# A change to a kernel

A Trainium2 kernel in raw Bass. Each change is traced through the code before it is run; then its result is given, and at the end why.

## The inputs

From the reference program:

~~~python
D_MODEL = 1024
BATCH = 1
SEQ = 512
DEPTH = 1
DEC_BATCH = 8
DEC_SEQ = 1
PAST_LEN = 1024
PAGE_SIZE = 128
HEAD_DIM = 64
POOL_WINDOWS = (2, 4, 8, 16)
POOL_WIDTH = D_MODEL // 4
POOL_GROUP = POOL_WIDTH // len(POOL_WINDOWS)
POOL_STATE = max(POOL_WINDOWS) - 1
NSA_WIDTH = D_MODEL // 2
NSA_HEADS = NSA_WIDTH // HEAD_DIM
NSA_KV_HEADS = 2
NSA_REP = NSA_HEADS // NSA_KV_HEADS
N_BRANCH = 3
CMP_BLOCK = 32
CMP_STRIDE = 16
CMP_HIDDEN = 2 * HEAD_DIM
SEL_BLOCK = 64
SEL_TOPK = 16
CMP_PER_SEL = SEL_BLOCK // CMP_STRIDE
WINDOW = 512
FORCE_BONUS = 1000.0
MEM_LEN = 256
MEM_WIDTH = D_MODEL - POOL_WIDTH - NSA_WIDTH
MEM_HEADS = 4
MEM_HEAD_DIM = MEM_WIDTH // MEM_HEADS
ROPE_DIM = HEAD_DIM // 4
ROPE_THETA = 500000.0
N_EXPERT_GROUPS = 4
EXPERTS_PER_GROUP = 8
TOP_K_INNER = 2
EXPERT_FF = 512
Q_BLOCK = 128
N_KV_SLOTS = 4
NSA_KV_WIDTH = N_BRANCH * 2 * NSA_KV_HEADS * HEAD_DIM
GATE_WIDTH = NSA_HEADS * N_BRANCH
EPS = 1e-6
~~~

The reference program's inputs, by name, type and shape:

~~~text
x_prompt: float32 [1, 512, 1024]
x_sample: float32 [8, 1, 1024]
cache_kv: float32 [1, 80, 128, 4, 2, 64]
cache_win: float32 [1, 8, 512, 2, 2, 64]
state_pool: float32 [1, 8, 15, 256]
cache_mem_kv: float32 [1, 8, 256, 2, 4, 64]
page_table: int32 [8, 8]
mem_prompt: float32 [1, 256, 1024]
g_attn: float32 [1, 1024]
w_in: float32 [1, 1024, 1816]
g_q: float32 [1, 64]
g_k: float32 [1, 3, 64]
pe_cmp: float32 [1, 2, 32, 64]
w_cmp1: float32 [1, 2, 2048, 128]
w_cmp2: float32 [1, 2, 128, 64]
w_pool: float32 [1, 4, 64, 64]
s_pool: float32 [1, 256]
g_mem: float32 [1, 1024]
w_mem_kv: float32 [1, 1024, 512]
g_mq: float32 [1, 64]
g_mk: float32 [1, 64]
g_mix: float32 [1, 1024]
w_out: float32 [1, 1024, 1024]
g_ffn: float32 [1, 1024]
w_router1: float32 [1, 1024, 4]
b_router1: float32 [1, 4]
w_router2: float32 [1, 1024, 4, 8]
b_router2: float32 [1, 4, 8]
w_gate: float32 [1, 4, 8, 1024, 512]
w_up: float32 [1, 4, 8, 1024, 512]
w_down: float32 [1, 4, 8, 512, 1024]
~~~

## The kernel

This version passes the check below. Parts that the changes do not touch are left out, as marked.

~~~python
from contextlib import ExitStack
import concourse.bass as bass
from concourse import mybir
F32 = mybir.dt.float32
BF16 = mybir.dt.bfloat16
I32 = mybir.dt.int32
U32 = mybir.dt.uint32
ALU = mybir.AluOpType
ACT = mybir.ActivationFunctionType
AX = mybir.AxisListType
P = 128
D = 1024
KD = D // P
# ... lines 14 to 41 left out
NEXP = 32
FF = 512
KF = FF // P
CAP = 64
# ... lines 46 to 48 left out
QMAX = (NTOK - 1) // CAP
UNIT = KD * FF
# ... lines 51 to 66 left out
C_EI = C_E8 + 8
C_TOK = C_EI + 64
C_CAP = C_TOK + TILES + 1
# ... lines 70 to 102 left out
        before = ((tout + P - tin < win) & (tout + P - tin > 0)) / np.float32(win)
# ... lines 104 to 133 left out
    def then(self, ins):
        self.n += 1
        ins.then_inc(self.sem, 1)
        self.eng.wait_ge(self.sem, self.n)
class Kernel:
# ... lines 139 to 142 left out
    def sb(self, name, shape, dt=F32, stack=None):
        return (stack or self.stack).enter_context(self.nc.sbuf_tensor(name, shape, dt))
    def sem(self, name, stack):
        self.n_sems += 1
        s = self.nc.alloc_semaphore(f"{name}_{self.n_sems}")
# ... lines 148 to 150 left out
    def close(self, stage):
        stage.close()
        self.nc.clear_and_free_semaphores(self.stage_sems)
        self.nc.all_engine_barrier()
        self.stage_sems = []
# ... lines 156 to 163 left out
    def project(self):
        nc, I, O = self.nc, self.ins, self.outs
        st = ExitStack()
# ... lines 167 to 181 left out
        S = lambda n: self.sem(n, st)
        consts_in, gains_in, head_in, win_in, wmem_in = S("consts_in"), S("gains_in"), S("head_in"), S("win_in"), S("wmem_in")
        x_in = [S(f"x_in{j}") for j in range(3)]
        dve_step = S("dve_step")
        xn_ready, xT_in_psum, xT_ready, z_in_psum, z_ready = (S(n) for n in (
            "xn_ready", "xT_in_psum", "xT_ready", "z_in_psum", "z_ready"))
        ms_ready, rms_ready, sq_ready, gms_ready, grms_ready, z_done, stored = (S(n) for n in (
# ... lines 189 to 254 left out
        def gpsimd(pool):
            pool.wait_ge(win_in, 64)
            src = I["cache_win"].rearrange("(b n) c -> b (n c)", b=NB)
            dst = O["win_s"].rearrange("(b n) c -> b (n c)", b=NB)
            w = (T - 1) * 256
            pool.dma_start(dst[:, 0:w].rearrange("b (a n) -> b a n", a=7), src[:, 256:256 + w].rearrange("b (a n) -> b a n", a=7)).then_inc(self.moved, 16)
            src = I["state_pool"].rearrange("(b n) c -> b (n c)", b=NB)
            dst = O["pool_s"].rearrange("(b n) c -> b (n c)", b=NB)
            pool.dma_start(dst[:, 0:(STATE - 1) * 256], src[:, 256:STATE * 256]).then_inc(self.moved, 16)
# ... lines 264 to 316 left out
        def scalar(act):
            def root(t):
                act.wait_ge(ms_ready, t + 1)
                nc.scalar.activation(stat[0:rows[t], t, 2:3], stat[0:rows[t], t, 1:2], ACT.Sqrt).then_inc(rms_ready, 1)
            def roots(t):
                n = groups(t)[1]
                act.wait_ge(gms_ready, t + 1)
                nc.scalar.activation(gstat[0:rows[t], t, 0:n], gstat[0:rows[t], t, 0:n], ACT.Sqrt).then_inc(grms_ready, 1)
            def take_x(t):
                act.wait_ge(xT_in_psum, t + 1)
                if t >= 2:
                    act.wait_ge(z_in_psum, done(t - 1))
                nc.scalar.copy(xT[:, t % 2, :, 0:rows[t]], pt[:, :, 0:rows[t]]).then_inc(xT_ready, 1)
            root(0)
            root(1)
            take_x(0)
            for t in range(n_items):
                r = rows[t]
                if t + 1 < n_items:
                    take_x(t + 1)
                if t + 2 < n_items:
                    root(t + 2)
                for a in range(chunks[t]):
                    act.wait_ge(z_in_psum, done(t) + a + 1)
                    dst = memz[:, t, :] if t < first else z[0:r, t - first, a * ZC:(a + 1) * ZC]
                    nc.scalar.copy(dst, in_psum(t, a)).then_inc(z_ready, 1)
                act.wait_ge(z_ready, done(t + 1))
                at, n = groups(t)
                if t >= 2:
                    act.wait_ge(z_done, t - 1)
                nc.scalar.activation(junk[0:r, t % 2, 0:n * HD], zt(t)[0:r, at:at + n * HD], ACT.Square).then_inc(sq_ready, 1)
                roots(t)
        def tensor(pe):
            def turn(t):
                r = rows[t]
                pe.wait_ge(xn_ready, t + 1)
                if t >= 1:
                    pe.wait_ge(xT_ready, t)
                for k in range(KD):
                    ins = nc.tensor.transpose(pt[:, k, 0:r], xn[0:r, t % 2, k:D:KD], self.c(C_ID, r, r))
                ins.then_inc(xT_in_psum, 1)
            def bank_free(t, a):
                if t == first and a < 2:
                    pe.wait_ge(z_ready, a + 1)
                if t > first:
                    pe.wait_ge(z_ready, done(t - 1) + a + 1)
            def product(t, a, k):
                r = rows[t]
                rhs = w_in[k][:, a * ZC:(a + 1) * ZC] if t >= first else w_mem[:, k, :]
                ins = nc.tensor.matmul(in_psum(t, a), xT[:, t % 2, k, 0:r], rhs, start=(k == 0), stop=(k == KD - 1))
                if k == KD - 1:
                    ins.then_inc(z_in_psum, 1)
            pe.wait_ge(consts_in, 16)
            turn(0)
            for t in range(n_items):
                if t + 1 < n_items:
                    turn(t + 1)
                pe.wait_ge(xT_ready, t + 1)
                if t == 0:
                    pe.wait_ge(wmem_in, 16)
                if t == first or t == sample:
                    for a in range(4):
                        bank_free(t, a)
                    for k in range(KD):
                        if t == first and k % 2 == 0:
                            pe.wait_ge(win_in, 16 * (k // 2 + 1))
                        for a in range(4):
                            product(t, a, k)
                else:
                    for a in range(chunks[t]):
                        bank_free(t, a)
                        for k in range(KD):
                            product(t, a, k)
        st.close()
# ... lines 391 to 406 left out
    def stream(self):
        nc, I, O = self.nc, self.ins, self.outs
        st = ExitStack()
        S = lambda n: self.sem(n, st)
# ... lines 411 to 413 left out
        xk, KsT, KwT, KmT, gxk, _, xv, gxv, _, Q, Qm, w2, w2pad, imp, scb, sst, kTn, gat, g64, hbias, zb, _, winK, memK = self.front_parts(
# ... lines 415 to 429 left out
        wk_in, mk_in = ([S(f"{n}_in{j}") for j in range(2)] for n in ("wk", "mk"))
        v_in, w_in_, zeroed, steps_d, vs_ready, xt_cleared, pe_ready = (S(n) for n in (
            "v_in", "cmp_w_in", "zeroed", "stream_dve", "vs_ready", "xt_cleared", "pe_ready"))
        small_in_psum, q_ready, turned, out_a, out_d, sorted_ = (S(n) for n in (
            "small_in_psum", "q_ready", "turned", "out_a", "out_d", "sorted"))
        hid_in_psum, hx_ready, he_ready, gel_ready, kc_in_psum, vc_in_psum, kc_ready, vc_ready = (S(n) for n in (
            "hid_in_psum", "hx_ready", "he_ready", "gel_ready", "kc_in_psum", "vc_in_psum", "kc_ready", "vc_ready"))
        gate_out, gate_in, gclamp, gexp, gsig = (S(n) for n in ("gate_out", "gate_in", "gclamp", "gexp", "gsig"))
        scored, cs_in_psum, ec, pc, imp_in_psum, es, ps_ready, pT_in_psum, pT_ready, o_in_psum, oT_ready, os_in_psum = (S(n) for n in (
            "scored", "cs_in_psum", "ec", "pc", "imp_in_psum", "es", "ps_ready", "pT_in_psum", "pT_ready", "o_in_psum", "oT_ready", "os_in_psum"))
        ps, z = self.ps, self.z
# ... lines 441 to 452 left out
        def half_free(eng, i):
            eng.wait_ge(sorted_, i + 1)
            eng.wait_ge(vs_ready, sum(s < NB for s, _ in HALVES[:i + 1]))
# ... lines 456 to 599 left out
        def sync(sp):
            sp.wait_ge(self.turned_x, N_ITEMS)
            sp.dma_start(w2[:, :, :], I["w_cmp2"].rearrange("q p n -> p q n")).then_inc(w_in_, 16)
            for i in range(4, len(HALVES)):
                half_free(sp, i - 4)
                if HALVES[i][0] == NB:
                    sp.wait_ge(self.stored, 16 * (2 + 4 * TILES + 5 + 1))
                self.load_half(sp, i)
            srcw = I["cache_win"].rearrange("(b p j) c -> b p j c", b=NB, j=4)
            srcm = I["cache_mem"].rearrange("(b p j) c -> b p j c", b=NB, j=2)
            for b in range(NB):
                sp.dma_start(Vw[:, b, :, :], srcw[b, :, :, 128:256]).then_inc(v_in, 16)
            for u in range(2):
                half_free(sp, len(HALVES) - 2 + u)
                for b in range(4):
                    sp.dma_start(Vm[u][:, b, :, :], srcm[4 * u + b, :, :, 256:512]).then_inc(v_in, 16)
# ... lines 616 to 875 left out
        st.close()
        return sync, gpsimd, vector, scalar, tensor
    def project_and_stream(self, st):
        project, stream = self.project(), self.stream()
        block = st.enter_context(self.nc.Block("project_and_stream"))
        @block.vector
        def _(dve):
            project[2](dve)
            stream[2](dve)
        @block.sync
        def _(sp):
            project[0](sp)
            stream[0](sp)
        @block.gpsimd
        def _(pool):
            project[1](pool)
            stream[1](pool)
        @block.scalar
        def _(act):
            project[3](act)
            stream[3](act)
        @block.tensor
        def _(pe):
            project[4](pe)
            stream[4](pe)
        self.close(st)
# ... lines 902 to 927 left out
        I = self.ins
# ... lines 929 to 939 left out
    def attend(self):
        nc, I, O = self.nc, self.ins, self.outs
        st = ExitStack()
        S = lambda n: self.sem(n, st)
        ps, z = self.ps, self.z
# ... lines 945 to 958 left out
        (mz_in, gclamp, gexp, steps, turned, out_a, out_d) = (S(n) for n in (
            "mz_in", "gate_clamped", "gate_exp", "attend_dve", "qk_turned", "qk_out_a", "qk_out_d"))
        (scores, peaks, exps, factors, weighed, weighed_d, p_turned, p_turned_d, pT_a, pT_d, valued, o_out) = (S(n) for n in (
            "scores", "peaks", "exps", "factors", "weighed", "weighed_d", "p_turned", "p_turned_d", "pT_a", "pT_d", "valued", "o_out"))
        (r_in_psum, rT_a, rT_d, y_in_psum, y_out, y_squared, s_in_psum, os_out, rs_out, ys_in_psum, ys_out) = (S(n) for n in (
            "r_in_psum", "rT_a", "rT_d", "y_in_psum", "y_out", "y_squared", "s_in_psum", "os_out", "rs_out", "ys_in_psum", "ys_out"))
        (squared, ssq_in_psum, ms_ready, root_ready, normed) = (S(n) for n in (
# ... lines 966 to 994 left out
        before_u = {u: last_of[(t - (1 if kind in ("sel", "win") else 2), kind)] for u, (t, kind, _) in enumerate(units) if t >= (1 if kind in ("sel", "win") else 2)}
# ... lines 996 to 1011 left out
        def sync(sp):
            sp.dma_start(self.bands, I["bands"]).then_inc(self.bands_in, 16)
            for j in range(2):
                sp.dma_start(mz[:, j, :], O["mem_p"][j * P:(j + 1) * P, :]).then_inc(mz_in, 16)
            self.load_mix(sp)
        def gpsimd(pool):
            def square(a):
                pool.wait_ge(ssq_in_psum, a + 1)
                if a == 0:
                    pool.wait_ge(os_out, 1)
                    pool.wait_ge(ys_out, 1)
                    nc.gpsimd.tensor_tensor(sqT[:, :, 0:NB], mT[:, :, T:NTOK], mT[:, :, T:NTOK], ALU.mult).then_inc(squared, 1)
                else:
                    t = a - 1
                    pool.wait_ge(o_out, t + 1)
                    m = mT[:, 2:KD, t * P:t * P + P]
                    nc.gpsimd.tensor_tensor(sqT[:, 2:KD, :], m, m, ALU.mult).then_inc(squared, 1)
            for v in range(NV):
                if v == 5:
                    square(0)
                for t in after_end(2, v):
                    square(t + 1)
            square(TILES)
        def tensor(pe):
            for n, (srcs, _) in enumerate(pre):
# ... lines 1037 to 1405 left out
        return st, (sync, gpsimd, vector, scalar, tensor)
    def mix(self):
        nc, I, O = self.nc, self.ins, self.outs
        st = ExitStack()
        S = lambda n: self.sem(n, st)
        ps = self.ps
        NT = TILES + 1
        mT, w_out, w_router, rows_g = self.mT, self.w_out, self.w_router, self.rows_g
        wout_in, x_in = self.wout_in, self.x4_in
        valued, p_turned, o_out, normed, NV = self.attend_sems
        h = xin = self.rows4
        hn = self.area[:, 0:2 * D].rearrange("p (j n) -> p j n", j=2)
        hT = self.area[:, 2 * D:4 * D].rearrange("p (j k t) -> p j k t", j=2, k=KD)
        spread = self.sqT.rearrange("p k n -> p (k n)")
        room, at = self.front[:, 4 * D + KD * NTOK:], 0
        lg, ro, both, prod, hot_tok, hot_w, slot_hot = (room[:, sum(ROUTE[:j]):sum(ROUTE[:j + 1])] for j in range(7))
        lg = lg.rearrange("p (t n) -> p t n", t=NT)
        ro = ro.rearrange("p (t n) -> p t n", t=NT)
        both = both.rearrange("p (t e) -> p t e", t=NT)
        prod, hot_tok, hot_w = (a.rearrange("p (t k e) -> p t k e", t=NT, k=2) for a in (prod, hot_tok, hot_w))
        slot_hot = slot_hot.rearrange("p (n s) -> p n s", s=CAP)
        one, total, rank, pw, row = self.kept()
# ... lines 1428 to 1433 stand in the diff
         l_out, lclear, lexp, hg_ready, pair_ready, cnt_in_psum, tot_in_psum, h_read, h_copied, hot_ready, hot_w_ready, table_in_psum, w_table_in_psum, table_ready) = (S(n) for n in names)
        gf, br = rows_g[:, 0:D], rows_g[:, D + 256:]
        many = prod[0:1, :, :, :].rearrange("p t k e -> p (t k e)")[:, 0:NEXP * QMAX]
        def sync(sp):
            sp.wait_ge(valued, NV)
            for i in range(2, NT):
                t = OUT_ORDER[i]
                sp.dma_start(xin[i][0:ROWS[t], :], I["x"][t * P:t * P + ROWS[t], :]).then_inc(x_in[i], 16)
            between = [(6, 7), (0, 1), (2,), (10,), (3,)]
            for i, t in enumerate(OUT_ORDER):
                r = ROWS[t]
                if i == 2:
                    sp.wait_ge(normed, TILES + 1)
                if i == 3:
                    sp.wait_ge(stored[1], 32)
                if i == NT - 1:
                    sp.wait_ge(h_in_psum, hcount[i])
                for u in between[i]:
                    self.load_unit(sp, u)
                sp.wait_ge(hn_ready, i + 1)
                sp.dma_start(self.hn_dram[t * P:t * P + r, :], hn[0:r, i % 2, :]).then_inc(stored[i % 2], 16)
                sp.dma_start(O["y"][t * P:t * P + r, :], h[i][0:r, :]).then_inc(stored[i % 2], 16)
            for u in (4, 9):
                self.load_unit(sp, u)
# ... lines 1458 to 1466 stand in the diff
            nc.gpsimd.memset(lg[:, :, :], 0.0).then_inc(cleared, 1)
            pool.wait_ge(table_ready, 1)
            pool.wait_ge(stored[0], 32 * ((NT + 1) // 2))
            pool.wait_ge(stored[1], 32 * (NT // 2))
# ... lines 1471 to 1476 stand in the diff
                t = OUT_ORDER[i]
                r, b = ROWS[t], 2 * (i % 2)
                pe.wait_ge(normed, i + 2)
                if i == 0:
                    pe.wait_ge(wout_in, 64)
                if i >= 2:
                    pe.wait_ge(h_read, i - 1)
                m = mT[:, :, t * P:t * P + r]
                if t < TILES:
                    for a in cols:
                        for k in range(KD):
                            ins = nc.tensor.matmul(ps[0:r, b + a, :], m[:, k, :], w_out[:, k, 512 * a:512 * a + 512], start=(k == 0), stop=(k == KD - 1))
                    ins.then_inc(h_in_psum, 1)
                else:
                    for k in range(KD):
                        for a in range(4):
                            ins = nc.tensor.matmul(ps[32 * a:32 * a + r, b, 0:256], m[:, k, :], w_out[:, k, 256 * a:256 * a + 256], start=(k == 0), stop=(k == KD - 1))
                            if k == KD - 1:
                                ins.then_inc(h_in_psum, 1)
# ... lines 1496 to 1514 left out
            def stay_awake(n):
                for _ in range(n):
# ... lines 1517 to 1555 left out
        def scalar(act):
            def route(i):
                r = ROWS[OUT_ORDER[i]]
                act.wait_ge(hT_in_psum, i + 1)
                if i >= 2:
                    act.wait_ge(l_in_psum, i - 1)
                nc.scalar.copy(hT[:, i % 2, :, 0:r], ps[:, 4:6, :].rearrange("p a (k t) -> p (a k) t", t=P)[:, :, 0:r]).then_inc(hT_ready, 1)
            for i, t in enumerate(OUT_ORDER):
                r = ROWS[t]
                if t == TILES:
                    act.wait_ge(h_in_psum, hcount[i])
                    for a in range(4):
                        ins = nc.scalar.copy(spread[0:r, 256 * a:256 * a + 256], ps[32 * a:32 * a + r, 2 * (i % 2), 0:256])
                    ins.then_inc(h_copied, 1)
                if i >= 1:
                    route(i - 1)
                act.wait_ge(hms, i + 1)
                nc.scalar.activation(sq[0:r, 1:2], sq[0:r, 0:1], ACT.Sqrt).then_inc(hroot, 1)
            route(NT - 1)
            act.wait_ge(lclear, 1)
            nc.scalar.activation(ro[:, :, 0:5], ro[:, :, 0:5], ACT.Exp).then_inc(lexp, 1)
        def vector(dve, late_scales):
# ... lines 1578 to 1666 left out
            ch.then(nc.vector.tensor_tensor(prod, one, each(ps[:, 7, 0:NT * NEXP].rearrange("p (t e) -> p t e", t=NT).unsqueeze(2)), ALU.mult))
            ch.then(nc.vector.tensor_reduce(rank, prod3, AX.X, ALU.add))
            nc.vector.tensor_tensor(slot_hot, rank.unsqueeze(2).broadcast_to([P, 2 * NT, CAP]),
                                    self.c(C_EI, CAP).unsqueeze(1).broadcast_to([P, 2 * NT, CAP]), ALU.is_equal).then_inc(hot_ready, 1)
            dve.wait_ge(lexp, 1)
            ch.then(nc.vector.tensor_reduce(f(54, 1), f(0, 4), AX.X, ALU.add))
            ch.then(nc.vector.tensor_scalar(f(55, 1), f(4, 1), 1.0, None, ALU.add))
            ch.then(nc.vector.tensor_tensor(f(54, 1), f(54, 1), f(55, 1), ALU.mult))
            ch.then(nc.vector.reciprocal(pw[:, :, 0:1], f(54, 1)))
            ch.then(nc.vector.tensor_tensor(pw[:, :, 1:2], pw[:, :, 0:1], f(4, 1), ALU.mult))
            nc.vector.tensor_tensor(hot_w, one, each(pw.unsqueeze(3)), ALU.mult).then_inc(hot_w_ready, 1)
            dve.wait_ge(table_in_psum, 1)
            ch.then(nc.vector.tensor_scalar(row, ps[:, 0, 0:NEXP], float(FAR), self.c(C_LAST, 1), ALU.add, ALU.min))
            for a in range(2):
                half = slice(CAP * a, CAP * a + CAP)
                ins = nc.vector.tensor_copy(self.pairs[half, :], row[half, a:NEXP:2])
            ins.then_inc(table_ready, 1)
            nc.vector.tensor_scalar(self.halves[:, 0:NEXP], row, 2.0, self.c(C_HALF, 1), ALU.mult, ALU.add)
            dve.wait_ge(tot_in_psum, 1)
            ch.then(nc.vector.tensor_copy(total, ps[:, 6, 64:64 + NEXP]))
# ... lines 1687 to 1721 stand in the diff
        return self.units[u % RING][h].rearrange("p (j d) -> p j d", d=D)
    def load_unit(self, sp, u, parts=(0, 1)):
        n, m = u // 3, u % 3
        if m < 2:
            src = self.ins[("w_gate", "w_up")[m]].rearrange("(e p k) f -> e p k f", p=P, k=KD)[n]
            for j in parts:
                sp.dma_start(self.gate_or_up(u, j), src[:, 4 * j:4 * j + 4, :]).then_inc(self.unit_in[j][u % RING], 16)
        else:
            src = self.ins["w_down"].rearrange("(e h p j) d -> e p h j d", h=2, p=P, j=KF // 2)[n]
            for j in parts:
                sp.dma_start(self.down_half(u, j), src[:, j, :, :]).then_inc(self.unit_in[j][u % RING], 16)
    def gather(self, pool, p):
        pool.indirect_dma_start(out=self.xg[:, p % 2, :], out_offset=None, in_=self.hn_dram,
                                in_offset=bass.IndirectOffsetOnAxis(ap=self.pairs[:, p:p + 1].bitcast(U32), axis=0),
                                bounds_check=NTOK - 1, oob_is_err=False).then_inc(self.xg_in[p % 2], 16)
    def experts(self):
        nc, I, O = self.nc, self.ins, self.outs
        st = ExitStack()
        S = lambda n: self.sem(n, st)
        ps, xg, xg_in, unit_in = self.ps, self.xg, self.xg_in, self.unit_in
        FH = FF // 2
        _, _, xT, gc, hh, yb = self.front_parts((UNIT, UNIT, 4 * KD * CAP, 2 * FH, 2 * FH, D))
# ... lines 1744 to 1747 left out
        (x_turned, xT_ready, gate_done, up_done, ge_ready, hh_ready, h_turned, hT_ready, y_in_psum, y_copied, y_out, steps) = (
            S(n) for n in ("x_turned", "xTe_ready", "gate_done", "up_done", "ge_ready", "hh_ready",
                           "h_turned", "hTe_ready", "ye_in_psum", "y_copied", "y_out", "experts_dve"))
        rows = O["y"].rearrange("n (a d) -> (n a) d", a=2)
        NU = 3 * NEXP
        first_half = S("first_half")
        uses = [(0, 0), (0, 1)] + [(n + d, m) for n in range(NEXP) for d, m in ((1, 0), (1, 1), (0, 2)) if n + d < NEXP]
        place = {3 * n + m: i for i, (n, m) in enumerate(uses)}
        (tile_free, o_w_in, o_xg_in, o_x_turned, o_xT, o_gate_up, o_ge, o_a1, o_hh, o_h_turned, o_hT, o_y_psum, o_y_ready, o_y_out) = (
            S(n) for n in ("tile_free", "o_w_in", "o_xg_in", "o_x_turned", "o_xT", "o_gate_up", "o_ge", "o_a1",
                           "o_hh", "o_h_turned", "o_hT", "o_y_psum", "o_y_ready", "o_y_out"))
        o_hot_ready, o_table_in_psum, o_tables_ready = (S(n) for n in ("o_hot_ready", "o_table_in_psum", "o_tables_ready"))
        NT = TILES + 1
        o_sizes = [2 * NT * NEXP, 2 * NT * CAP, 4 * NT * NOVER, NEXP * QMAX, 3 * NEXP, 60, NOVER, NOVER * NEXP]
        o_prod, o_slot_hot, o_tile_hot, o_many, o_scan, o_place, o_row, o_last = (self.w_b[:, sum(o_sizes[:j]):sum(o_sizes[:j + 1])] for j in range(8))
        o_slot_hot = o_slot_hot.rearrange("p (n s) -> p n s", s=CAP)
        o_tile_hot = o_tile_hot.rearrange("p (n m s) -> p n m s", m=2, s=NOVER)
        o_x = xT[:, 0, 0:4, :].rearrange("p k s -> p (k s)").rearrange("p (k s) -> p k s", s=CAP)
        def needed(eng):
            return eng.If(eng.value_load(self.n_over[0:1, 0:1], min_val=0, max_val=NOVER) > 0)
        def scatter(pool, n, slot, sem):
# ... lines 1769 to 1777 stand in the diff
                n, m = (u - RING) // 3, (u - RING) % 3
                sp.wait_ge(first_half, place[u - RING] + 1)
                self.load_unit(sp, u, (0,))
                sp.wait_ge((gate_done, up_done, y_in_psum)[m], 2 * n + 2)
                self.load_unit(sp, u, (1,))
            with needed(sp):
                sp.wait_ge(y_in_psum, 2 * NEXP)
                vg, vu = (I[w].rearrange("(e p k) f -> e p k f", p=P, k=KD) for w in ("w_gate", "w_up"))
                vd = I["w_down"].rearrange("(e h p j) d -> e p h j d", h=2, p=P, j=KF // 2)
                with sp.Fori(0, NOVER) as j:
                    sp.wait_ge(tile_free, j + 1)
                    e = sp.value_load(self.over_e[0:1, bass.ds(j, 1)], min_val=0, max_val=NEXP - 1)
# ... lines 1790 to 1797 stand in the diff
                if n % 2 == 0 and n // 2 + 3 < NEXP // 2:
                    pool.wait_ge(x_turned, n + 4)
                    self.gather(pool, n // 2 + 3)
                pool.wait_ge(y_copied, n + 1)
                if n >= 1:
                    pool.wait_ge(y_out, 16 * n)
                scatter(pool, n, n % 2, y_out)
            pool.wait_ge(self.moved, 32)
            pool.wait_ge(y_out, 16 * NEXP)
            with needed(pool):
                pool.wait_ge(x_turned, NEXP)
                pool.wait_ge(y_copied, NEXP)
                pool.wait_ge(o_tables_ready, 1)
                pool.sem_inc(tile_free, 1)
                for j in range(NOVER):
                    n = NEXP + j
                    pool.indirect_dma_start(out=xg[0:CAP, 0, :], out_offset=None, in_=self.hn_dram,
                                            in_offset=bass.IndirectOffsetOnAxis(ap=self.over_rows[:, j:j + 1].bitcast(U32), axis=0),
                                            bounds_check=NTOK - 1, oob_is_err=False).then_inc(o_xg_in, 16)
                    pool.wait_ge(o_y_ready, j + 1)
# ... lines 1818 to 1825 stand in the diff
                for k in range(chunks):
                    dst, src = ps[:, out, m * k:m * k + m], rows[:, k:w:chunks]
                    if k == 0:
                        ins = nc.tensor.matmul(dst, src, ident, start=True, stop=True)
                    else:
                        ins = nc.tensor.transpose(dst, src, ident)
                return ins
            def arrived(u, half):
                pe.wait_ge(unit_in[half][u % RING], 16 * (u // RING + 1))
            def gate_up(n):
                pe.wait_ge(xT_ready, n // 2 * 2 + 2)
                slot = n % 2
                for m, bank, done in ((0, slot, gate_done), (1, 2 + slot, up_done)):
                    w = [self.gate_or_up(3 * n + m, j) for j in range(2)]
                    for k in range(KD):
                        if k % 4 == 0:
                            arrived(3 * n + m, k // 4)
                        for h in range(2):
                            ins = nc.tensor.matmul(ps[h * CAP:h * CAP + CAP, bank, 0:FH], xT[:, n // 2 % 2, k, CAP * slot:CAP * slot + CAP], w[k // 4][:, k % 4, h * FH:h * FH + FH],
                                                   start=(k == 0), stop=(k == KD - 1))
# ... lines 1846 to 1886 left out
            with needed(pe):
# ... lines 1888 to 1892 left out
                        ins = nc.tensor.matmul(ps[CAP * a:CAP * a + CAP, 0, 0:2 * NOVER], o_slot_hot[0:r, n, :], o_tile_hot[0:r, n, :, :].rearrange("p m s -> p (m s)"),
                                               start=(n == 0), stop=(n == 2 * NT - 1))
                ins.then_inc(o_table_in_psum, 1)
                with pe.Fori(0, NOVER) as j:
                    pe.wait_ge(o_xg_in, j * 16 + 16)
                    turn(4, xg[0:CAP, 0, :], KD).then_inc(o_x_turned, 1)
                    pe.wait_ge(o_xT, j + 1)
                    pe.wait_ge(o_w_in, j * 48 + 48)
                    for u in range(2):
                        for k in range(KD):
                            for h in range(2):
                                ins = nc.tensor.matmul(ps[h * CAP:h * CAP + CAP, 2 * u, 0:FH], o_x[:, k, :], self.gate_or_up(u, k // 4)[:, k % 4, h * FH:h * FH + FH],
                                                       start=(k == 0), stop=(k == KD - 1))
                    ins.then_inc(o_gate_up, 1)
                    pe.wait_ge(o_hh, j + 1)
                    turn(5, hh[:, 0, :], KF // 2).then_inc(o_h_turned, 1)
                    pe.wait_ge(o_hT, j + 1)
                    for k in range(KF):
                        h, i = k // (KF // 2), k % (KF // 2)
                        for a in range(2):
# ... lines 1913 to 1920 stand in the diff
                nc.vector.tensor_copy(xT[:, p % 2, 4 * half:4 * half + 4, :].rearrange("p k s -> p (k s)"), ps[:, 4, :]).then_inc(xT_ready, 1)
            def act_fn(n):
                slot = n % 2
                g, u = ps[0:2 * CAP, slot, 0:FH], ps[0:2 * CAP, 2 + slot, 0:FH]
                dve.wait_ge(ge_ready, n + 1)
                ch.then(nc.vector.scalar_tensor_tensor(gc[:, slot, :], gc[:, slot, :], 1.0, g, ALU.add, ALU.mult))
                dve.wait_ge(up_done, n * 2 + 2)
                nc.vector.tensor_tensor(hh[:, slot, :], gc[:, slot, :], u, ALU.mult).then_inc(hh_ready, 1)
            def take_h(n):
                dve.wait_ge(h_turned, n + 1)
                nc.vector.tensor_copy(hT[:, :, :].rearrange("p k s -> p (k s)"), ps[:, 5, 0:KF * CAP]).then_inc(hT_ready, 1)
            take_x(0, 0)
            take_x(0, 1)
            for n in range(NEXP):
                act_fn(n)
                if n + 2 < NEXP:
                    take_x(n // 2 + 1, n % 2)
                take_h(n)
            with needed(dve):
                dve.wait_ge(y_in_psum, 2 * NEXP)
                one, total, rank, pw, _ = self.kept()
# ... lines 1942 to 1944 left out
                experts, steps_of = self.c(C_EI, NEXP), self.c(C_CAP, QMAX)
# ... lines 1946 to 1975 left out
                ch.then(nc.vector.tensor_tensor(hot, tile.unsqueeze(2).broadcast_to([P, 2 * NT, NOVER]),
                                                self.c(C_EI + 1, NOVER).unsqueeze(1).broadcast_to([P, 2 * NT, NOVER]), ALU.is_equal))
                ch.then(nc.vector.tensor_tensor(weighted, hot, pw.rearrange("p t k -> p (t k)").unsqueeze(2).broadcast_to([P, 2 * NT, NOVER]), ALU.mult))
                for k in range(2):
                    ins = nc.vector.scalar_tensor_tensor(hot[:, k:2 * NT:2, :], self.c(C_TOK, NT).unsqueeze(2).broadcast_to([P, NT, NOVER]), -float(FAR), hot[:, k:2 * NT:2, :], ALU.add, ALU.mult)
                ins.then_inc(o_hot_ready, 1)
                dve.wait_ge(o_table_in_psum, 1)
                ch.then(nc.vector.tensor_scalar(o_row, ps[:, 0, 0:NOVER], float(FAR), self.c(C_LAST, 1), ALU.add, ALU.min))
                nc.vector.tensor_copy(self.over_rows[:, :], o_row[0:CAP, :])
                nc.vector.tensor_scalar(self.halves[:, NEXP:NTILE], o_row, 2.0, self.c(C_HALF, 1), ALU.mult, ALU.add)
                nc.vector.tensor_scalar(self.slot_w[:, NEXP:NTILE], ps[:, 0, NOVER:2 * NOVER], 0.5, None, ALU.mult).then_inc(o_tables_ready, 1)
                with dve.Fori(0, NOVER) as j:
                    g, u, v = ps[:, 0, 0:FH], ps[:, 2, 0:FH], gc[:, 0, :]
                    dve.wait_ge(o_x_turned, j + 1)
                    nc.vector.tensor_copy(o_x.rearrange("p k s -> p (k s)"), ps[:, 4, 0:KD * CAP]).then_inc(o_xT, 1)
                    dve.wait_ge(o_gate_up, j + 1)
                    dve.wait_ge(o_ge, j + 1)
                    nc.vector.scalar_tensor_tensor(v, v, 1.0, g, ALU.add, ALU.mult).then_inc(o_a1, 1)
                    dve.wait_ge(o_a1, j + 1)
# ... lines 1995 to 2002 stand in the diff
                    act.wait_ge(hh_ready, n - 1)
                nc.scalar.activation(gc[:, n % 2, :], ps[0:2 * CAP, n % 2, 0:FH], ACT.Tanh, scale=0.5).then_inc(ge_ready, 1)
            def take_y(n):
                act.wait_ge(y_in_psum, n * 2 + 2)
                if n >= 2:
                    act.wait_ge(y_out, 16 * (n - 1))
                nc.scalar.activation(yb[:, n % 2, :], ps[0:2 * CAP, 6 + n % 2, :], ACT.Copy, scale=self.slot_w[:, n:n + 1]).then_inc(y_copied, 1)
            tanh(0)
            for n in range(1, NEXP):
                tanh(n)
                take_y(n - 1)
            take_y(NEXP - 1)
            with needed(act):
                act.wait_ge(y_out, 16 * NEXP)
                with act.Fori(0, NOVER) as j:
                    act.wait_ge(o_gate_up, j + 1)
# ... lines 2019 to 2025 stand in the diff
        with self.stack:
            self.moved = self.sem("moved", self.stack)
            self.pages = sb("pages", [1, NB * NB], I32)
            self.pe_pos = sb("pe_pos", [P, 2, 16])
            self.w_a = sb("w_a", [P, 3 * KD * FF])
            self.w_b = sb("w_b", [P, 3 * KD * FF])
            self.raw = self.w_a[:, 0:8192].rearrange("p (s a b c) -> p s a b c", s=4, a=2, b=2)
            self.w1 = self.w_a[:, 8192:12288].rearrange("p (q l n) -> p q l n", q=2, l=16)
            self.kv_in = [self.sem(f"kv_in{j}", self.stack) for j in range(4)]
            self.unit_in = [[self.sem(f"unit_in{j}_{h}", self.stack) for j in range(RING)] for h in range(2)]
            self.xg_in = [self.sem(f"xg_in{j}", self.stack) for j in range(2)]
            self.pages_in, self.w1_in = self.sem("pages_in", self.stack), self.sem("w1_in", self.stack)
            self.ps = self.stack.enter_context(nc.psum_tensor("ps", [P, 8, 512], F32))
            self.pz = self.ps[:, 0:4, :]
            self.pt = self.ps[:, 4:6, :].rearrange("p a (k t) -> p (a k) t", t=P)
            self.gate_dram = nc.dram_tensor("gate_dram", [NB, 24], F32).ap()
            self.hn_dram = nc.dram_tensor("hn_dram", [NTOK, D], F32).ap()
            self.consts = sb("consts", [P, CW])
            self.pairs = sb("pairs", [P, NEXP // 2], I32)
            self.over_rows = sb("over_rows", [CAP, NOVER], I32)
            self.halves = sb("halves", [P, NTILE], I32)
            self.slot_w = sb("slot_w", [P, NTILE])
            self.xg = sb("xg", [P, 2, D])
            self.over_e = sb("over_e", [1, NOVER], I32)
            self.n_over = sb("n_over", [1, 1], I32)
            self.spare = sb("spare", [P, NSEQ * 192 + 768])
            self.os_buf = self.spare[:, NSEQ * 192:]
            self.o_s = self.os_buf[0:NB, :]
            self.kcv = self.spare[:, 0:NSEQ * 192]
            self.kcT = self.kcv[:, 0:NSEQ * 64].rearrange("p (s n) -> p s n", s=NSEQ)
            self.vc = self.kcv[0:64, NSEQ * 64:].rearrange("p (s n) -> p s n", s=NSEQ)
            room = sb("room", [P, FRONT + (TILES + 1) * ZW])
            self.front = room[:, 0:FRONT]
            self.z = room[:, FRONT:].rearrange("p (t c) -> p t c", c=ZW)
            halves = lambda a: [a[:, 0:HALF], a[:, HALF:UNIT]]
            late = 2 * UNIT + PARTS
            self.units = [halves(w[:, UNIT * j:UNIT * j + UNIT]) for w in (self.w_a, self.w_b) for j in range(3)]
# ... lines 2063 to 2070 stand in the diff
    from concourse.bass_utils import run_bass_kernel_spmd
    f = {k: np.asarray(v) for k, v in inputs.items()}
    heads = [g * R + r for r in range(R) for g in range(G)]
    col = lambda base, unit, order: [base + o * unit + j for o in order for j in range(unit)]
    kv = 768
    order = (list(range(256)) + col(256, HD, heads)
             + [kv + ((br * 2 + 0) * G + g) * HD + j for br in range(3) for g in range(G) for j in range(HD)]
             + list(range(1560, 1816))
             + [kv + ((br * 2 + 1) * G + g) * HD + j for br in range(3) for g in range(G) for j in range(HD)]
             + [1536 + h * 3 + br for br in range(3) for h in heads])
    mixed = list(range(256)) + col(256, HD, heads) + list(range(768, 1024))
    arrays = {
        "consts": constants()[0], "bands": constants()[1],
        "x": np.concatenate([f["x_prompt"][0], f["x_sample"][:, 0]], 0),
        "mem": f["mem_prompt"][0],
        "w_in": f["w_in"][0][:, order],
        "w_mem": f["w_mem_kv"][0],
        "g_rows": np.concatenate([f["g_attn"], f["g_mem"]], 0),
        "g_head": np.concatenate([np.tile(f["g_q"][0], H), np.repeat(f["g_k"][0][:, None], G, 1).reshape(-1),
                                  np.tile(f["g_mq"][0], MH), np.tile(f["g_mk"][0], MH)]),
# ... lines 2091 to 2120 left out
~~~

## The check

Each version is built for the chip and then run in the instruction-level simulator with its race detector on. The run must end, and the outputs must be finite and agree with the reference within bounds. A version can fail by a data race, a semaphore race, a deadlock, NaN or inf, wrong values, a read of memory that it has not written, or a refusal by the build. The simulator fills memory that was never written with NaN and refuses most reads of bytes that still belong to an earlier tile.

## Change 1, to the kernel above

~~~diff
--- before.py
+++ after.py
@@ -1428,6 +1428,7 @@
         sq = self.sq
         hcount = [sum(4 if t == TILES else 1 + (t == OUT_ORDER[-1]) for t in OUT_ORDER[:i + 1]) for i in range(NT)]
         stored = [S(f"h_stored{j}") for j in range(2)]
+        asked = S("first_gathers_asked")
         names = ("mix_dve", "cleared", "h_in_psum", "hms", "hroot", "hn_ready", "hT_in_psum", "hT_ready", "l_in_psum",
                  "l_out", "lclear", "lexp", "hg_ready", "pair_ready", "cnt_in_psum", "tot_in_psum", "h_read", "h_copied", "hot_ready", "hot_w_ready", "table_in_psum", "w_table_in_psum", "table_ready")
         (steps, cleared, h_in_psum, hms, hroot, hn_ready, hT_in_psum, hT_ready, l_in_psum,
@@ -1458,9 +1459,10 @@
             sp.wait_ge(stored[0], 32 * ((NT + 1) // 2))
             sp.wait_ge(stored[1], 32 * (NT // 2))
             sp.wait_ge(l_in_psum, NT)
-            self.load_unit(sp, 8)
             sp.wait_ge(l_out, NT)
-            self.load_unit(sp, 5)
+            sp.wait_ge(asked, 1)
+            for u in (5, 8):
+                self.load_unit(sp, u)
         def gpsimd(pool):
             pool.wait_ge(valued, NV)
             nc.gpsimd.memset(both[:, :, :], 0.0).then_inc(cleared, 1)
@@ -1471,6 +1473,7 @@
             pool.wait_ge(l_in_psum, NT)
             for p in range(2):
                 self.gather(pool, p)
+            pool.sem_inc(asked, 1)
         def tensor(pe, last_ssq):
             ident = lambda n: self.consts[0:n, C_ID:C_ID + n]
             def out_proj(i, cols=(0, 1)):
@@ -1687,35 +1690,42 @@
             ch.then(nc.vector.tensor_tensor(many.rearrange("p (e q) -> p e q", q=QMAX), total[0:1, :].unsqueeze(2).broadcast_to([1, NEXP, QMAX]),
                                             self.c(C_CAP, QMAX, 1).unsqueeze(1).broadcast_to([1, NEXP, QMAX]), ALU.is_gt))
             ch.then(nc.vector.tensor_reduce(f(60, 1)[0:1, 0, :], many, AX.X, ALU.add))
-            nc.vector.tensor_copy(self.n_over[:, :], f(60, 1)[0:1, 0, :])
+            ch.then(nc.vector.tensor_copy(self.n_over[:, :], f(60, 1)[0:1, 0, :]))
             dve.wait_ge(w_table_in_psum, 1)
-            nc.vector.tensor_scalar(self.slot_w[:, 0:NEXP], ps[:, 1, 0:NEXP], 0.5, None, ALU.mult)
+            ch.then(nc.vector.tensor_scalar(self.slot_w[:, 0:NEXP], ps[:, 1, 0:NEXP], 0.5, None, ALU.mult))
         return st, (sync, gpsimd, vector, scalar, tensor)
-    def attend_and_mix(self):
+    def attend_to_experts(self):
         self.alloc_mix()
         st_a, attend = self.attend()
         st_m, mix = self.mix()
-        with self.nc.Block("attend_and_mix") as block:
+        st_e, experts = self.experts()
+        with self.nc.Block("attend_to_experts") as block:
             @block.sync
             def _(sp):
                 attend[0](sp)
                 mix[0](sp)
+                experts[0](sp)
             @block.gpsimd
             def _(pool):
                 attend[1](pool)
                 mix[1](pool)
+                experts[1](pool)
             @block.vector
             def _(dve):
                 mix[2](dve, attend[2](dve))
+                experts[2](dve)
             @block.scalar
             def _(act):
                 attend[3](act)
                 mix[3](act)
+                experts[3](act)
             @block.tensor
             def _(pe):
                 mix[4](pe, attend[4](pe))
+                experts[4](pe)
         st_a.close()
-        self.close(st_m)
+        st_m.close()
+        self.close(st_e)
     def gate_or_up(self, u, j):
         return self.units[u % RING][j].rearrange("p (k f) -> p k f", k=KD // 2)
     def down_half(self, u, h):
@@ -1769,9 +1779,7 @@
             pool.indirect_dma_start(out=rows, out_offset=bass.IndirectOffsetOnAxis(ap=self.halves[:, n:n + 1].bitcast(U32), axis=0),
                                     in_=yb[:, slot, :], in_offset=None, bounds_check=2 * NTOK - 1, oob_is_err=False,
                                     compute_op=ALU.add).then_inc(sem, 16)
-        block = st.enter_context(nc.Block("experts"))
-        @block.sync
-        def _(sp):
+        def sync(sp):
             again = [3 * n + m + RING for n, m in uses[:24]]
             again += [u for u in range(RING, NU) if u not in again]
             for u in again:
@@ -1790,8 +1798,7 @@
                     for u, v in enumerate((vg, vu)):
                         sp.dma_start(self.w_a[:, UNIT * u:UNIT * u + UNIT].rearrange("p (k f) -> p k f", k=KD), v[bass.ds(e, 1), :, :, :].rearrange("e p k f -> (e p) k f")).then_inc(o_w_in, 16)
                     sp.dma_start(self.w_a[:, 2 * UNIT:3 * UNIT].rearrange("p (h j d) -> p h j d", h=2, d=D), vd[bass.ds(e, 1), :, :, :, :].rearrange("e p h j d -> (e p) h j d")).then_inc(o_w_in, 16)
-        @block.gpsimd
-        def _(pool):
+        def gpsimd(pool):
             pool.wait_ge(x_turned, 2)
             self.gather(pool, 2)
             for n in range(NEXP):
@@ -1818,8 +1825,7 @@
                     scatter(pool, n, 0, o_y_out)
                     pool.wait_ge(o_y_out, 16 * (j + 1))
                     pool.sem_inc(tile_free, 1)
-        @block.tensor
-        def _(pe):
+        def tensor(pe):
             def turn(out, rows, chunks):
                 m, w = rows.shape
                 ident = self.consts[0:m, C_ID:C_ID + m]
@@ -1913,8 +1919,7 @@
                             ins = nc.tensor.matmul(ps[a * CAP:a * CAP + CAP, 6, :], hT[:, i, h * CAP:h * CAP + CAP], self.down_half(2, h)[:, i, 512 * a:512 * a + 512],
                                                    start=(k == 0), stop=(k == KF - 1))
                     ins.then_inc(o_y_psum, 1)
-        @block.vector
-        def _(dve):
+        def vector(dve):
             ch = Chain(dve, steps)
             def take_x(p, half):
                 dve.wait_ge(x_turned, 2 * p + half + 1)
@@ -1995,8 +2000,7 @@
                     nc.vector.tensor_tensor(hh[:, 0, :], v, u, ALU.mult).then_inc(o_hh, 1)
                     dve.wait_ge(o_h_turned, j + 1)
                     nc.vector.tensor_copy(hT[:, :, :].rearrange("p k s -> p (k s)"), ps[:, 5, 0:KF * CAP]).then_inc(o_hT, 1)
-        @block.scalar
-        def _(act):
+        def scalar(act):
             def tanh(n):
                 act.wait_ge(gate_done, n * 2 + 2)
                 if n >= 2:
@@ -2019,7 +2023,7 @@
                     nc.scalar.activation(gc[:, 0, :], ps[:, 0, 0:FH], ACT.Tanh, scale=0.5).then_inc(o_ge, 1)
                     act.wait_ge(o_y_psum, j + 1)
                     nc.scalar.activation(yb[:, 0, :], ps[:, 6, :], ACT.Copy, scale=self.slot_w[:, bass.ds(j + NEXP, 1)]).then_inc(o_y_ready, 1)
-        self.close(st)
+        return st, (sync, gpsimd, vector, scalar, tensor)
     def run(self):
         nc = self.nc
         sb = self.sb
@@ -2063,8 +2067,7 @@
             self.units += [halves(room[:, at:at + UNIT]) for at in (late + HALF, late + HALF + UNIT, 0, UNIT)]
             self.units.append([self.spare[:, 0:HALF], room[:, late:late + HALF]])
             self.project_and_stream(ExitStack())
-            self.attend_and_mix()
-            self.experts()
+            self.attend_to_experts()
 def kernel(**inputs):
     import numpy as np
     import concourse.bacc as bacc
~~~

### Trace

1. The diff by hunk.
   - Mix gains semaphore `asked`.
   - Mix `sync`: units 5 and 8 now load together, after `l_out` and `asked`.
   - Mix `gpsimd`: `pool.sem_inc(asked, 1)` after gathers 0 and 1.
   - Mix `vector`: the writes of `n_over` and `slot_w[:, 0:NEXP]` go through `ch.then`.
   - `attend_to_experts` puts the three stages in one Block, so the `close` between mix and experts goes, with its semaphore clear and barrier.
   - `experts()` now returns five plain functions instead of decorating a Block. `run` calls the merged method.

2. Can `asked` close a cycle? SP waits for `stored[0]` 96, `stored[1]` 64, `l_in_psum` 5, `l_out` 5, then `asked` 1. Pool increments it after `table_ready`, the same stored counts, and `l_in_psum`. `table_ready` comes from DVE after `table_in_psum`, whose inputs are logits and one-hot tables. Unit 5 is expert 1's down matrix and unit 8 is expert 2's, so only experts' PE code needs them, and it stands after mix's. There is one increment and one waiter. No cycle.

3. Do units 5 and 8 overwrite live bytes? Slot 8 is columns 0..4095 of `room`: `hn` in 0..2047 and `hT` in 2048..4095. The `hn` stores are covered by `stored`, and PE's last read of `hT` by `l_in_psum` 5. Slot 5 is the last third of `w_b`, whose `l_out` wait still precedes it. Both loads only move later. The eleven first loads are now 6, 7, 0, 1, 2, 10, 3, 4, 9, 5, 8.

4. What does experts write first, now without a barrier? Pool waits `x_turned` 2 before gather 2, so `xg` slot 0 is reused only after PE's two half turns. SP's first reload waits `first_half`, an experts semaphore that starts at zero. PE turns `xg` slot 0 into bank 4 after the gather; its `xg_in` wait is in lines left out. DVE's `take_x(0, 0)` waits `x_turned` 1, behind all of mix's DVE code.

5. Can PE's write to bank 4 meet a mix reader? The printed mix reader of banks 4 and 5 is ACT's `route`, which reads `ps[:, 4:6, :]` and increments `hT_ready`. Its logits precede `l_in_psum` 5. DVE reaches `table_ready` only after routing, and the gathered rows exist only after that. At that point DVE may still read bank 6 (`total`) and bank 1 (`slot_w`). Bank 4 differs from both, so there is no collision.

6. Banks 0 to 3 and 5 to 7. `gate_up(0)` begins with `pe.wait_ge(xT_ready, n // 2 * 2 + 2)`, which is 2. Those two increments follow the last mix DVE instruction, the `slot_w` read of bank 1, and `ch.then` waits for that one. Banks 0 and 2 are therefore written after mix's reads of 0, 1 and 6. Banks 5, 6 and 7 come later still, behind `hh_ready` and its successors. The last expert pair uses the same banks with experts' own waits.

7. SBUF reuse between stages. `front_parts` gives two UNITs, columns 0..8191; then `xT` is 8192..10239, `gc` 10240..10751, `hh` 10752..11263 and `yb` 11264..12287. Mix's `room` starts at 4096 + 8*520 = 8256, so `xT` lies over the end of `mT` and over routing tables such as `prod`, `hot_tok`, `hot_w` and `slot_hot`. Does `take_x(0, 0)` overwrite a table PE still reads? DVE has waited `table_in_psum` and `w_table_in_psum`, after which PE is done with `slot_hot` and both weighted tables. ACT's read of `ro` ended with `lexp`, also waited. `mT` was read by PE earlier in its own order, and `x_turned` follows.

8. ACT's and PE's other writes. `tanh(0)` writes `gc` after `gate_done` 2, hence after `xT_ready` 2. `yb` is written after `y_in_psum` 2. Both lie behind mix's whole DVE program.

9. `slot_w`. Who orders DVE's write before ACT's `scale=self.slot_w[:, n:n + 1]`? For n = 0 the chain is `ch.then`, `take_x`, `act_fn(0)`, `hh_ready`, PE, `y_in_psum` 2, ACT. For n = 15 and n = 31 it is further on. Ordered.

10. `halves` is written without an increment, and pool reads it in `scatter`. The Trainium skill's GPSIMD and TensorE pages describe VectorE's queue as strict FIFO, and the later `ch.then` instructions complete before `take_x`. Pool's scatter 0 waits `y_copied` 1, at the end of the chain of step 9. Several chained instructions stand between, so the write has landed.

11. `n_over` is loaded by every engine in `needed`. DVE itself has waited for the write through `ch.then`, the case that lost its barrier. PE passed `xT_ready`; SP passed `gate_done`, `up_done` or `y_in_psum`; pool passed `y_out` 512; ACT passed `y_copied`'s predecessors. All follow the write.

12. Does scatter-add on `O["y"]` race with mix's row stores? Pool waited `stored[0]` 32*3 = 96 and `stored[1]` 32*2 = 64 in mix. Tiles i = 0, 2, 4 give 96 and i = 1, 3 give 64, two DMAs each. All y and `hn_dram` stores have landed before the first gather, let alone the first scatter.

13. Semaphore lifetime. The experts' Chain uses `experts_dve`, distinct from `mix_dve`, both counting from zero. Final `close(st_e)` follows the Block; `y_out` reached 512 under pool's wait. Persistent, made in `run`: 1 + 4 + 22 + 2 + 2 = 31. Printed attend names are at least 35, mix 26, experts 12 + 1 + 14 + 3 = 30. That is about 122 plus a few left out, under the 256 on the core, of which some are reserved.

14. SBUF held by three stages at once: lines 1744 to 1747, where `hT` of experts is made, are left out. `hT` holds 256 fp32 columns, 1 KiB per partition, so any growth is small. The nested `@block` decorators printed in `experts` are all converted, and no use of `block` remains in its printed code.

15. Weighing. The riskiest new access is PE's transpose into bank 4 and DVE's `xT` write over mix's tables. The first is closed by `table_ready` with the gather, the second by `dve.wait_ge(w_table_in_psum, 1)`. The two new `ch.then` calls cover `n_over` and `slot_w`. No printed fault remains, so the forecast is a pass; the residual risk is in the unseen allocations.

Verdict before the run: it passes the check (chance of passing: 85 in 100).

### Result

The version passed the check. It also gave the right result on a Trainium2 chip.

## Why change 1 passed

A near version failed with a data race:

~~~text
RaceCondition: Single-core race (core 0)
WRITE(room) without proper synchronization with prior op READ(room) which is DVE instruction #568, but this WRITE is only synchronized with DVE instructions through #567.
Prior Instruction I-4489 : DVE TensorCopy wait:S[mix_dve_142]>=43 out=[dt.int32@n_over_set:[[1, 1], [1, 1]]] in=[dt.float32@room_set+8496:[[22596, 1], [1, 1]]] 
Current Instruction I-4493 : DVE TensorCopy wait:S[x_turned_165]>=1 out=[dt.float32@room_set+8192:[[22596, 128], [1, 512]]] in=[dt.float32@ps_set+2048:[[4096, 128], [1, 512]]]  update:S[xTe_ready_166]++1
~~~

From that version to this one:

~~~diff
--- before.py
+++ after.py
@@ -1691,7 +1691,7 @@
                                             self.c(C_CAP, QMAX, 1).unsqueeze(1).broadcast_to([1, NEXP, QMAX]), ALU.is_gt))
             ch.then(nc.vector.tensor_reduce(f(60, 1)[0:1, 0, :], many, AX.X, ALU.add))
-            nc.vector.tensor_copy(self.n_over[:, :], f(60, 1)[0:1, 0, :])
+            ch.then(nc.vector.tensor_copy(self.n_over[:, :], f(60, 1)[0:1, 0, :]))
             dve.wait_ge(w_table_in_psum, 1)
-            nc.vector.tensor_scalar(self.slot_w[:, 0:NEXP], ps[:, 1, 0:NEXP], 0.5, None, ALU.mult)
+            ch.then(nc.vector.tensor_scalar(self.slot_w[:, 0:NEXP], ps[:, 1, 0:NEXP], 0.5, None, ALU.mult))
         return st, (sync, gpsimd, vector, scalar, tensor)
     def attend_to_experts(self):
~~~

The merge removes `self.close(st_m)` with its `all_engine_barrier()`, so experts' first DVE instruction follows mix's last ones directly. `take_x(0, 0)` writes `xT` over `room` columns 8192 to 8703. Mix's count of overflow tiles, `f(60, 1)`, lies inside that range, at 8496 in the message. DVE itself reads it to fill `n_over`.

In the near version that copy had no `ch.then`. The message says so exactly: DVE instruction #568 reads `room_set+8496`, and the write of `xT` is synchronized only through #567. Its wait on `x_turned` gives no later DVE tick, and the intervening `dve.wait_ge(w_table_in_psum, 1)` stood there too and did not help.

The passing version wraps the copy in `ch.then`, so DVE waits for its completion before going on. The `slot_w` write is chained as well; which of the two chained waits would suffice alone was not run. In the kernel before the change, the barrier in `close` separated the two.

The vector page says its DRAIN is no data-visibility fence, but measures only read-after-write. The passing version ran correctly on the chip; the near version on a chip was not run.

The trace in hindsight. The forecast was right. Step 15 noted that the new `ch.then` calls cover `n_over` and `slot_w`, but the trace treated them as guards for those outputs, not for the read of `f(60, 1)` beneath `xT`. Step 7 found the overlap yet asked only about PE's and ACT's reads.

Step 15 is false in "the second by `dve.wait_ge(w_table_in_psum, 1)`": the near version has that wait and races; `ch.then` on the copy closes it. Step 10 is false in "GPSIMD and TensorE pages describe VectorE's queue as strict FIFO": the TensorE and PSUM pages do, the GPSIMD page does not.

The totals 31, 35, 26, 30 and 122 recount. Steps 3, 4, 7 and 14 lean on left-out lines for `area`, the `xg_in` wait, `mT` and `hT`; the pass settles these for the checker.

To carry over. When a barrier between two stages is removed, check the last unchained reads of the old stage against the first writes of the new one over the same SBUF columns, on the same engine too; a wait on another engine's semaphore covers the writing engine's own reads only if that other engine had itself waited for them, directly or through another.
